# A change to a kernel

A Trainium2 kernel in Tile. Each change is traced through the code before it is run; then its result is given, and at the end why.

## The inputs

From the reference program:

~~~python
D_MODEL = 2048
BATCH = 1
SEQ = 256
DEPTH = 1
DEC_BATCH = 8
DEC_SEQ = 4
PAST_LEN = 2048
PAGE_SIZE = 128
GDN_HEADS = 8
GDN_DK = 128
GDN_DV = 128
GDN_WIDTH = GDN_HEADS * GDN_DV
CONV_WIDTH = 4
CONV_CH = GDN_HEADS * (2 * GDN_DK + GDN_DV)
RET_HEADS = 8
RET_DK = 128
RET_DV = 128
RET_QK = RET_HEADS * RET_DK
RET_WIDTH = RET_HEADS * RET_DV
MIX_WIDTH = GDN_WIDTH + RET_WIDTH
N_IN = CONV_CH + GDN_WIDTH + 2 * GDN_HEADS + 2 * RET_QK + 2 * RET_WIDTH
A_COL_START = CONV_CH + GDN_WIDTH + GDN_HEADS
DECAY_PROJ_SCALE = 0.1
D_FF = 5632
MACARON_WEIGHT = 0.5
N_ADA = 9
CHUNK = 64
ROPE_BASE = 10000.0
NORM_EPS = 1e-6
L2_EPS = 1e-6
kernel_name = "hymba_gdn_retention_macaron_adaln_step"
_first_inputs = setup_inputs
_narrow_inputs = setup_inputs
~~~

The reference program's inputs, by name, type and shape:

~~~text
x_prompt: float32 [1, 256, 2048]
x_sample: float32 [8, 4, 2048]
state_gdn: float32 [1, 8, 8, 128, 128]
state_conv: float32 [1, 8, 3, 3072]
state_ret: float32 [1, 8, 8, 128, 128]
c_prompt: float32 [1, 2048]
c_sample: float32 [8, 2048]
w_ada: float32 [1, 2048, 18432]
b_ada: float32 [1, 18432]
norm_ffn1: float32 [1, 2048]
w1_gate: float32 [1, 2048, 5632]
w1_up: float32 [1, 2048, 5632]
w1_down: float32 [1, 5632, 2048]
norm_mix: float32 [1, 2048]
w_in: float32 [1, 2048, 8208]
conv_w: float32 [1, 4, 3072]
a_log: float32 [1, 8]
dt_bias: float32 [1, 8]
gdn_norm_w: float32 [1, 128]
ret_gn_w: float32 [1, 1024]
ret_gn_b: float32 [1, 1024]
w_out: float32 [1, 2048, 2048]
norm_ffn2: float32 [1, 2048]
w2_gate: float32 [1, 2048, 5632]
w2_up: float32 [1, 2048, 5632]
w2_down: float32 [1, 5632, 2048]
w_ada_final: float32 [2048, 4096]
b_ada_final: float32 [4096]
norm_final: float32 [2048]
~~~

## The kernel

This version passes the check below. Parts that the changes do not touch are left out, as marked.

~~~python
from contextlib import ExitStack
import numpy as np
import concourse.bacc as bacc
import concourse.bass as bass
import concourse.tile as tile
from concourse import bass_utils, mybir
F32 = mybir.dt.float32
F32R = mybir.dt.float32r
AF = mybir.ActivationFunctionType
ALU = mybir.AluOpType
AX = mybir.AxisListType
PSUM = bass.MemoryType.PSUM
P = 128
D = 2048
NC = D // P
SEQ = 256
NB = 8
NTS = 4
NS = NB * NTS
T = SEQ + NS
DFF = 5632
NF = DFF // P
H = 8
HG = 4
GK = 11
NG = NF // GK
EPS = 1e-6
XP = 3 + SEQ + NB * 7
XY = XP - 3
PAST = 2048
BIG = 1e30
def constants():
    r = np.arange(P)
    row, col = r[:, None], r[None, :]
# ... lines 35 to 41 stand in the diff
    c["mD"] = np.where(col < row, 0.0, BIG)
    c["mD4"] = np.where((col < row) & blk, 0.0, BIG)
    c["mT"] = np.where(row <= col, 0.0, -BIG)
    c["mT4"] = np.where((row <= col) & blk, 0.0, -BIG)
    c["neg1"] = -1.0 * ((row // 2 == col // 2) & (col < row))
    for m in (2, 4, 8, 16, 32, 64):
        j = np.arange(64)
        cc = (j // m) * 2 * m + m + j % m
        c[f"z{m}"] = 1.0 * ((row // (2 * m) == cc[None, :] // (2 * m)) & (row % (2 * m) < m))
    hh = r // NS
    c["oneh"] = 1.0 * (hh[:, None] == np.arange(HG)[None, :])
# ... lines 53 to 62 left out
    dtr = np.where(row <= col, np.exp(np.maximum(col - row, 0)[None] * lg[:, None, None]), 0.0) * sc
# ... lines 64 to 77 left out
CONST, DTR = constants()
# ... lines 79 to 83 left out
CW = _o
PRM = [("cT", NC * 9), ("bias", 11 * NC), ("gain", 4 * NC), ("conv_w", 24 * 4), ("hist", 24 * 24),
       ("gnw", 1), ("rgw", 8), ("rgb", 8), ("alog", 18), ("dtb", 18), ("wba", NC * 16)]
POFF = {}
_o = 0
for _k, _n in PRM:
# ... lines 90 to 96 stand in the diff
        self.tasks = []
# ... lines 98 to 104 stand in the diff
            if t[0] <= self.slot:
# ... lines 106 to 112 stand in the diff
        while self.tasks:
            self.pump()
LAG = 3
def build(tc, a):
    nc = tc.nc
    es = ExitStack()
    pool = lambda name, bufs=1, **kw: es.enter_context(tc.tile_pool(name=name, bufs=bufs, **kw))
    cp = pool("cp")
    raw = pool("raw", 4)
# ... lines 122 to 124 left out
    nrm = pool("nrm", 2)
    acc = pool("acc", 3, space=PSUM)
    pada = pool("pada", 1, space=PSUM)
    mp = pool("mp", 4, space=PSUM)
# ... lines 129 to 137 stand in the diff
        o, n = POFF[name]
        return prm[:, o:o + n]
    ident = cp.tile([P, P], F32, name="ident")
    cst = cp.tile([P, CW - P], F32, name="cst")
    xd = drp.tile([P, NC, T], F32, name="xd")
    ones1 = cp.tile([P, 1], F32, name="ones1")
    V.memset(ones1, 1.0)
    mhalf = cp.tile([P, 4], F32, name="mhalf")
    G.memset(mhalf, -0.5)
# ... lines 147 to 152 stand in the diff
    gain = pv("gain").rearrange("p (s b) -> p s b", s=4)
    def bc(ap, shape):
        return ap.to_broadcast(shape)
    def b4(ap):
        return ap.rearrange("p (b t) -> p b t", t=NTS)
    res = {}
    def ada_tile(ps, k, w, n):
        for c in range(4):
            E.matmul(ps[32 * c:32 * c + 32, :n], cS[:, k, :], w[:, n * c:n * c + n],
                     start=(k == 0), stop=(k == NC - 1), skip_group_check=True, tile_position=(0, 32 * c))
    def ada_turn(ps, n):
        s = adar.tile([P, 512], F32, name="adas")
        S.activation(s[:, :n], ps[:, :n], AF.Copy, scale=0.5)
        tp = mp.tile([P, 512], F32, name="mp")
        for j in range(n // P):
            E.transpose(tp[:, P * j:P * j + P], s[:, P * j:P * j + P], ident)
        return tp[:, :n].rearrange("p (j c m) -> p j c m", c=4, m=32)
# ... lines 170 to 178 left out
    class Seg:
        def __init__(self, seg, kind, gi=0):
            self.seg, self.kind, self.gi = seg, kind, gi
# ... lines 182 to 192 left out
    class Feed:
        def __init__(self, items):
            self.q = items
            self.i = 0
            self.cur = None
            self.debt = 0.0
            self.ahead = []
# ... lines 200 to 202 left out
                w = raw.tile([P, D], F32, name="raw")
                nc.sync.dma_start(out=w, in_=a["wada"][SEGPOS[self.q[s][0]], k])
                self.ahead.append(w)
        def tick(self, rate):
            self.debt += rate
            while self.debt >= 1.0:
                self.debt -= 1.0
                self.one()
        def one(self):
            if self.i >= len(self.q) * NC:
                return
            s, k = divmod(self.i, NC)
            if k == 0:
                self.cur = Seg(*self.q[s])
            if not self.ahead:
                self.load()
            self.cur.step(k, self.ahead.pop(0))
            self.i += 1
        def until(self, nseg):
            while self.i < min(nseg, len(self.q)) * NC:
                self.one()
    def wsplit(r, k0, k1):
        n = (k1 - k0) * P
        hi = hilo.tile([P, 8 * P], F32R, name="whi")
        lo = hilo.tile([P, 8 * P], F32R, name="wlo")
        src = r[:, k0 * P:k1 * P]
# ... lines 229 to 251 stand in the diff
    TOK = ((0, 128, 0, 0), (128, 128, 0, 128), (160, 32, 96, 256))
# ... lines 253 to 263 stand in the diff
                src = self.ss if j == NC - 2 else sq
                for t, (c, n, w, o) in enumerate(TOK):
                    E.matmul(self.ps[:, t:t + 1], src[:, c:c + P], ones1, start=(j == NC - 2 and t == 0),
                             stop=(j == NC - 1), skip_group_check=True)
        def rows(self):
            s2 = nrm.tile([P, 3], F32, name="s2")
            V.tensor_scalar(s2, self.ps[:, :3], 1.0 / D, EPS, op0=ALU.mult, op1=ALU.add)
            r = nrm.tile([P, 3], F32, name="r")
            G.tensor_tensor(r, s2, mhalf[:, :3], ALU.pow)
            rb = mp.tile([P, 512], F32, name="mp")
            for t, (c, n, w, o) in enumerate(TOK):
                E.matmul(rb[:, o:o + n], r[:, t:t + 1].to_broadcast([P, P]), ident[:, w:w + n],
                         start=True, stop=True, skip_group_check=True)
# ... lines 277 to 299 stand in the diff
            hi = hH[:, j, :SEQ]
            S.activation(hi, t, AF.Identity, bias=B[:, j, 0:1])
            V.scalar_tensor_tensor(hL[:, j, :SEQ], t, B[:, j, 0:1], hi.bitcast(F32), ALU.add, ALU.subtract)
# ... lines 303 to 309 stand in the diff
        t = nrm.tile([P, NB, NTS], F32, name="rs")
        V.tensor_tensor(t, b4(ps[:, SEQ:T]), bc(g[:, j, 1:9].unsqueeze(2), [P, NB, NTS]), ALU.mult)
        V.tensor_tensor(b4(xT[:, j, SEQ:]), b4(x0[:, SEQ:]), t, ALU.add)
    class Ffn:
        def __init__(self, wd, gseg, feed, es):
            self.fp = es.enter_context(tc.tile_pool(name="ffn", bufs=2))
            self.wd, self.gseg, self.feed = wd, gseg, feed
        def acts(self):
            return (self.fp.tile([P, GK, T], F32R, name="aH"), self.fp.tile([P, GK, T], F32R, name="aL"))
        def act(self, pg, pu, aH, aL, i):
            th = self.fp.tile([P, T], F32, name="th")
            S.activation(th, pg[:, :T], AF.Tanh, scale=0.5)
            t1 = self.fp.tile([P, T], F32, name="t1")
            V.scalar_tensor_tensor(t1, th, 1.0, pg[:, :T], ALU.add, ALU.mult)
            V.tensor_tensor(t1, t1, pu[:, :T], ALU.mult)
            split(aH[:, i], aL[:, i], t1)
        def gate_up(self, wg, wu, rate):
            aH, aL = self.acts()
            for i in range(GK):
                pg = block(wg[i], NC, hH, hL)
                self.feed.tick(rate)
                pu = block(wu[i], NC, hH, hL)
# ... lines 332 to 338 stand in the diff
                    nxt.load()
                ps = block(self.wd[g, j], GK, aH, aL)
                self.feed.tick(rate)
# ... lines 342 to 350 stand in the diff
            nxt = f.gate_up(wg[s], wu[s], rates[0] if g == 1 else rates[1])
            if g == 1:
                f.feed.until(1)
# ... lines 354 to 360 stand in the diff
    feed = Feed([(2, "GQ"), (4, "A", 1), (3, "B")])
# ... lines 362 to 431 stand in the diff
    norm_to_h(nm, res[4], res[3])
    feed2 = Feed([(8, "GQ"), (10, "A", 3), (9, "B")])
    nm = mixer(tc, a, locals())
    feed = feed2
    for _ in range(2):
        feed.one()
    norm_to_h(nm, res[7], res[6])
# ... lines 439 to 459 stand in the diff
    V, S, G, E = nc.vector, nc.scalar, nc.gpsimd, nc.tensor
    pv, bc, mp, acc, xT, hH, hL = (L[k] for k in ("pv", "bc", "mp", "acc", "xT", "hH", "hL"))
    ident, ones1, mhalf, feed, res = (L[k] for k in ("ident", "ones1", "mhalf", "feed", "res"))
    block, split, residual, side, b4 = (L[k] for k in ("block", "split", "residual", "side", "b4"))
    es = ExitStack()
    c1 = es.enter_context(tc.tile_pool(name="mc", bufs=1))
    w2 = es.enter_context(tc.tile_pool(name="mw", bufs=2))
    w1 = es.enter_context(tc.tile_pool(name="mw1", bufs=1))
    cst = L["cst"]
# ... lines 469 to 480 stand in the diff
    rgw = sm.tile([P, 16], F32, name="rgw")
    o0 = POFF["rgw"][0]
    V.tensor_scalar(rgw, L["prm"][:, o0:o0 + 16], 0.5, None, op0=ALU.mult)
    def mm(out, lhsT, rhs, start=True, stop=True):
        E.matmul(out, lhsT, rhs, start=start, stop=stop, skip_group_check=True)
# ... lines 486 to 489 left out
    def bc2(ap, n):
        return bc(ap.unsqueeze(1), [P, 2, n])
# ... lines 492 to 495 left out
    pba = acc.tile([P, 512], F32, name="acc")
# ... lines 497 to 505 left out
        ba = w2.tile([16, T], F32, name="xp")
# ... lines 507 to 526 left out
        V.tensor_scalar(beta, th, 0.5, 0.5, op0=ALU.mult, op1=ALU.add)
        betah = t18("betah")
        V.tensor_scalar(betah, beta, 0.5, None, op0=ALU.mult)
# ... lines 530 to 537 left out
        V.tensor_scalar(ww, ee, 1.0, None, op0=ALU.add)
# ... lines 539 to 546 left out
        V.tensor_scalar(y, y, 0.0, None, op0=ALU.max)
# ... lines 548 to 632 left out
    def gdn_norm(o, eq):
        on = w2.tile([P, P], F32, name="on", bufs=3)
        ss = w2.tile([P, 1], F32, name="oss")
        S.activation(on, o, AF.Square, accum_out=ss)
# ... lines 637 to 639 left out
        V.tensor_scalar(on, o, r, None, op0=ALU.mult)
        return on
    def ret_norm(o):
# ... lines 643 to 646 left out
        r0 = w2.tile([P, 1], F32, name="rv0")
        V.tensor_scalar(r0, mv[:, 1:2], EPS, None, op0=ALU.add)
        r = w2.tile([P, 1], F32, name="rv1")
        G.tensor_tensor(r, r0, mhalf[:, :1], ALU.pow)
        on = w2.tile([P, P], F32, name="on", bufs=3)
        V.tensor_scalar(on, o, mv[:, 0:1], r, op0=ALU.subtract, op1=ALU.mult)
        return on
    grp = {}
# ... lines 655 to 675 stand in the diff
            V.scalar_tensor_tensor(y, xp[:, i:i + XY], cw[:, bi, i:i + 1], y, ALU.mult, ALU.add)
        t = xp[:, :XY]
        S.activation(t, y, AF.Tanh, scale=0.5)
        V.scalar_tensor_tensor(dst, t[:, :SEQ], 1.0, y[:, :SEQ], ALU.add, ALU.mult)
        st = t[:, SEQ + 3:XY]
        sy = y[:, SEQ + 3:XY]
        n7 = (NB - 1) * 7
        s7 = lambda ap: ap[:, :n7].rearrange("p (b s) -> p b s", s=7)[:, :, 0:4]
        V.scalar_tensor_tensor(sdst[:, 0:NB - 1], s7(st), 1.0, s7(sy), ALU.add, ALU.mult)
        V.scalar_tensor_tensor(sdst[:, NB - 1], st[:, n7:n7 + 4], 1.0, sy[:, n7:n7 + 4], ALU.add, ALU.mult)
    def gate(ps, dst, sdst):
        t = w1.tile([P, T], F32, name="ct")
        S.activation(t, ps[:, :T], AF.Tanh, scale=0.5)
# ... lines 689 to 711 stand in the diff
        for n in ("q", "k"):
            sq[n] = w2.tile([P, SEQ], F32, name="gsq")
            S.activation(sq[n], f[n], AF.Square)
        yield 2
        pr = bank()
        for c, col in enumerate(cols):
            mm(pr[:, P * c:P * c + P], sc["g18"][:, col:col + 1].to_broadcast([P, P]), cc("tri"))
        for i in range(4):
            mm(pr[:, 2 * P + i:2 * P + i + 1], sq["qk"[i // 2]][:, ch[i % 2]], ones1)
        eq, brk, bh, nb = token_scalars(pr[:, 2 * P:2 * P + 4], 2, slice(h, h + 9, 8))
        d0, d1 = decays(pr, cols, cc("mD"), cc("mT"))
# ... lines 723 to 765 left out
        qs = w2.tile([P, P], F32, name="qs")
# ... lines 767 to 787 left out
        V.scalar_tensor_tensor(mix[:, h, ch[1]], p3[:, :P], gnw, f["z"][:, ch[1]], ALU.mult, ALU.mult)
    order = [("sg", "gs", 0), ("sr", "rs", 0), ("sg", "gs", 1), ("sr", "rs", 1)]
    states = {}
    def load_state(n, hh):
        src, _, g = order[n]
        s = w2.tile([P, NB, P], F32, name="st8", bufs=4)
        nc.sync.dma_start(out=s, in_=a[src][g * HG + hh])
        states[n, hh] = s
    def reload_task(n):
        yield 16
# ... lines 798 to 810 stand in the diff
        yield
    def state_update(kd, vn, sts, glf, n):
        _, dst, g = order[n]
        for q in range(2):
            vb = w1.tile([P, 4, P], F32, name="vb")
            for b in range(4):
                V.tensor_scalar(vb[:, b], vn, cc("bsel")[:, 4 * q + b:4 * q + b + 1], None, op0=ALU.mult)
            yield
            for hh in range(HG):
                r = slice(NS * hh, NS * hh + NS)
                pu = bank()
                mm(pu, kd[r], vb[r].rearrange("p b e -> p (b e)"))
                glf(sts[hh][:, 4 * q:4 * q + 4], pu.rearrange("p (b e) -> p b e", b=4), hh, q)
                if hh % 2:
                    yield
                if q:
                    nc.gpsimd.dma_start(out=a[dst][g * HG + hh], in_=sts[hh])
        if n + 1 < len(order):
            side.add(reload_task(n + 1))
    def grp3(ap):
        return ap.rearrange("p (h n) -> p h n", h=HG)
    def gdn_group(g):
# ... lines 833 to 840 stand in the diff
        S.activation(sq, gt["kq"], AF.Square)
        yield 2
        pr = bank()
        mm(pr[:, :P], sc["g18"][:, col:col + 1].to_broadcast([P, P]), cc("tri4"))
        mm(pr[:, P:P + 1], sq[:, 1], ones1)
        mm(pr[:, P + 1:P + 2], sq[:, 0], ones1)
        eq, brk, bh, nb = token_scalars(pr[:, P:P + 2], 1, slice(col, col + 1))
        d0, d1 = decays(pr, [col], cc("mD4"), cc("mT4"))
        yield
        pk = bank()
        mm(pk[:, :P], kS, kS)
        mm(pk[:, P:2 * P], kS, qS)
# ... lines 853 to 857 left out
        V.tensor_tensor(Tn[:, 0], Lm[:, 0], cc("neg1"), ALU.mult)
        V.tensor_tensor(Tn[:, 0], Tn[:, 0], ident, ALU.add)
        V.tensor_tensor(d1[:, 0], pk[:, P:2 * P], d1[:, 0], ALU.mult)
        kd = w1.tile([P, P], F32, name="kdS")
        bv = w1.tile([P, P], F32, name="bvS")
# ... lines 863 to 870 stand in the diff
        E.transpose(pt[:, :P], sk[:, :P], ident)
        E.transpose(pt[:, P:2 * P], sk[:, P:], ident)
        V.scalar_tensor_tensor(bv, pt[:, :P], nb[:, 0:1], bv, ALU.mult, ALU.add)
        qs = w1.tile([P, P], F32, name="qsS")
        V.tensor_scalar(qs, pt[:, P:2 * P], sc["egc"][:, col:col + 1], None, op0=ALU.mult)
        yield
        pn = bank()
        mm(pn[:, :P], Tt[:, 0], bv)
        vn = w1.tile([P, P], F32, name="vnS")
        S.activation(vn, pn[:, :P], AF.Copy)
        yield
        po = bank()
        mm(po[:, :P], d1[:, 0], vn)
# ... lines 884 to 889 stand in the diff
                               ALU.mult, ALU.mult)
        yield
        def upd(s, pu, hh, q):
            for b in range(4):
                i = g * 32 + hh * NB + 4 * q + b
                V.scalar_tensor_tensor(s[:, b], s[:, b], sc["glS"][:, i:i + 1], pu[:, b], ALU.mult, ALU.add)
        yield from state_update(kd, vn, sts, upd, n)
    cosT, sinT = cc("cos"), cc("sin")
    def rotary(ps, dst, sdst):
        t = w1.tile([P, T], F32, name="ct")
        u = w1.tile([P, T], F32, name="cy")
# ... lines 901 to 905 left out
    def ret_head(h):
        g, hh = divmod(h, HG)
        gt = group("R", g)
        cs = slice(NS * hh, NS * hh + NS)
        f = {}
        for n, i, w in (("k", 1, 0), ("q", 0, 1)):
            f[n] = w1.tile([P, SEQ], F32, name="r" + n)
            ps = block(a["win"][32 + 8 * i + h], NC, hH, hL)
            feed.tick(RATE)
            rotary(ps, f[n], gt["kq"][:, w, cs])
        f["v"] = w1.tile([P, SEQ], F32, name="rv")
        ps = block(a["win"][48 + h], NC, hH, hL)
# ... lines 918 to 929 stand in the diff
        G.tensor_tensor(mix[:, 8 + h, c], y, z, ALU.mult)
    def ret_task(h, f):
        dt = w2.tile([P, P], F32, name="dtr")
        nc.gpsimd.dma_start(out=dt, in_=a["dtr"][h])
        yield 4
        pk = bank()
        for c in range(2):
            mm(pk[:, P * c:P * c + P], f["k"][:, ch[c]], f["q"][:, ch[c]])
# ... lines 938 to 960 left out
        qs = w2.tile([P, P], F32, name="qs")
        V.tensor_scalar(qs, p1[:, :P], cc("qdr")[:, h:h + 1], None, op0=ALU.mult)
        V.tensor_tensor(qs, qs, p1[:, P:2 * P], ALU.add)
        V.scalar_tensor_tensor(St, St, float(np.exp(P * LG[h])), p1[:, 2 * P:3 * P], ALU.mult, ALU.add)
        nc.gpsimd.dma_start(out=a["rp"][h], in_=St)
        on1 = ret_norm(qs)
        yield
        while "gate" not in f:
            yield 1
        p2 = bank()
        E.transpose(p2[:, :P], on0, ident)
        ret_out(p2[:, :P], h, ch[0], f["z"][:, ch[0]])
        yield 4
# ... lines 974 to 988 stand in the diff
        E.transpose(pk[:, 2 * P:3 * P], vS, ident)
        pT = w2.tile([P, 2, P], F32, name="d1")
        V.tensor_tensor(pT[:, 0], pk[:, :P], dtr4[:, g], ALU.mult)
        kd = w1.tile([P, P], F32, name="kdS")
# ... lines 993 to 1000 stand in the diff
        o = w1.tile([P, P], F32, name="qsS")
        V.tensor_scalar(o, pt[:, :P], cc("qdr4")[:, g:g + 1], None, op0=ALU.mult)
# ... lines 1003 to 1008 stand in the diff
        wv, bv = rgw[:, g * HG:g * HG + HG], rgw[:, 8 + g * HG:8 + g * HG + HG]
        V.tensor_tensor(grp3(y), grp3(p3[:, :P]), bc(wv.unsqueeze(2), [P, HG, NS]), ALU.mult)
        V.tensor_tensor(grp3(y), grp3(y), bc(bv.unsqueeze(2), [P, HG, NS]), ALU.add)
        V.tensor_tensor(mix[:, 8 + g * HG:8 + g * HG + HG, SEQ:], grp3(y), grp3(gt["z"]), ALU.mult)
        yield
        def upd(s, pu, hh, q):
            V.scalar_tensor_tensor(s, s, float(np.exp(NTS * LG[g * HG + hh])), pu, ALU.mult, ALU.add)
        yield from state_update(kd, vt, sts, upd, n)
    for kind, i in ORDER:
        if (kind, i) == ("G", 2):
            side.add(reload_task(0))
        if kind in "GR":
            (gdn_head if kind == "G" else ret_head)(i)
        else:
            side.add((gdn_group if kind == "sG" else ret_group)(i))
# ... lines 1024 to 1054 stand in the diff
           ("sg", (H, P, NB, P)), ("sr", (H, P, NB, P))]
    outs = [("yT", (P, NC * T)), ("gp", (H, P, P)), ("gs", (H, P, NB, P)), ("rp", (H, P, P)),
            ("rs", (H, P, NB, P)), ("cv", (P, 24 * 27))]
    return ins, outs
def pack(x_prompt, x_sample, state_gdn, state_conv, state_ret, c_prompt, c_sample,
         w_ada, b_ada, norm_ffn1, w1_gate, w1_up, w1_down, norm_mix, w_in, conv_w, a_log, dt_bias,
         gdn_norm_w, ret_gn_w, ret_gn_b, w_out, norm_ffn2, w2_gate, w2_up, w2_down,
         w_ada_final, b_ada_final, norm_final):
    n = lambda v: np.asarray(v)
    ca = lambda v: np.ascontiguousarray(v)
    x = np.concatenate([n(x_prompt).reshape(SEQ, D), n(x_sample).reshape(NS, D)], 0)
    xT = x.T.reshape(NC, P, T).transpose(1, 0, 2).reshape(P, NC * T)
    c9 = np.concatenate([n(c_prompt), n(c_sample)], 0)
    cT = c9.T.reshape(NC, P, 9).transpose(1, 0, 2).reshape(P, NC * 9)
    ch = lambda v: n(v).reshape(-1, P).T
    wi = n(w_in)[0]
# ... lines 1071 to 1077 stand in the diff
    hr = np.repeat(np.arange(HG), NS)
    def by18(v):
        v = n(v)[0]
        return np.concatenate([np.broadcast_to(v, (P, H)), np.broadcast_to(v, (P, H)),
                               v[hr][:, None], v[HG + hr][:, None]], 1)
    prm = {
        "cT": cT,
        "bias": np.concatenate([ch(b_ada), ch(b_ada_final)], 1),
        "gain": np.concatenate([ch(norm_ffn1), ch(norm_mix), ch(norm_ffn2), ch(norm_final)], 1),
        "conv_w": n(conv_w)[0].reshape(4, 24, P).transpose(2, 1, 0).reshape(P, 96),
        "hist": n(state_conv)[0].reshape(NB, 3, 24, P).transpose(3, 2, 0, 1).reshape(P, 24 * 24),
        "gnw": ch(gdn_norm_w), "rgw": ch(ret_gn_w), "rgb": ch(ret_gn_b),
        "alog": by18(a_log), "dtb": by18(dt_bias),
        "wba": wi[:, o1:o2].reshape(NC, P, 16).transpose(1, 0, 2).reshape(P, NC * 16),
    }
# ... lines 1093 to 1109 stand in the diff
def unpack(r):
    y = r["yT"].reshape(P, NC, T).transpose(2, 1, 0).reshape(T, D)
    cv = r["cv"].reshape(P, 24, 9, 3).transpose(2, 3, 1, 0).reshape(9, 3, 24 * P)
    ca = np.ascontiguousarray
    return (ca(y[:SEQ][None]), ca(y[SEQ:].reshape(NB, NTS, D)),
            r["gp"].reshape(1, 1, H, P, P), ca(cv[:1][None]), r["rp"].reshape(1, 1, H, P, P),
            ca(r["gs"].transpose(2, 0, 1, 3)[None]), ca(cv[1:][None]), ca(r["rs"].transpose(2, 0, 1, 3)[None]))
def kernel(**inputs):
    nc = bacc.Bacc("TRN2", target_bir_lowering=False, num_devices=1)
    ins, outs = dims()
    aps = {k: nc.dram_tensor(k, s, F32, kind="ExternalInput").ap() for k, s in ins}
# ... lines 1121 to 1125 left out
    res = bass_utils.run_bass_kernel_spmd(nc, [pack(**inputs)], core_ids=[0])
    r = {k: np.asarray(res.results[0][k]) for k, _ in outs}
    return unpack(r)
~~~

## The check

Each version is built for the chip and then run in the instruction-level simulator with its race detector on. The run must end, and the outputs must be finite and agree with the reference within bounds. A version can fail by a data race, a semaphore race, a deadlock, NaN or inf, wrong values, a read of memory that it has not written, or a refusal by the build. The simulator fills memory that was never written with NaN and refuses most reads of bytes that still belong to an earlier tile. Tile gives a tile its slot at its first write; tiles of one tag take their slots in the order in which the code first writes them, while other ready work may be reordered; a deadlock over slots is found when the kernel is built.

## Change 1, to the kernel above

~~~diff
--- before.py
+++ after.py
@@ -35,7 +35,6 @@
     blk = (row // NTS) == (col // NTS)
     c = {}
     c["ident"] = np.eye(P)
-    c["ones"] = np.ones((P, P))
     c["tri"] = (row <= col) * 1.0
     c["tri4"] = (row <= col) * blk * 1.0
     c["bd4"] = blk * 1.0
@@ -90,7 +89,7 @@
     POFF[_k] = (_o, _n)
     _o += _n
 PW = _o
-KORD = [0, 1, 2, 3, 8, 9, 10, 11, 4, 5, 6, 7, 12, 13, 14, 15]
+PW0 = NC * 9 + 15 * NC
 LG = [float(np.log1p(-(2.0 ** (-5.0 - h)))) for h in range(H)]
 class Side:
     def __init__(self):
@@ -98,7 +97,6 @@
         self.slot = 0
     def add(self, gen):
         self.tasks.append([self.slot, gen])
-        print('ADD', gen.__name__, gen.gi_frame.f_locals.get('h',gen.gi_frame.f_locals.get('g',gen.gi_frame.f_locals.get('n'))), self.slot, len(self.tasks))
     def pump(self):
         self.slot += 1
         for t in self.tasks:
@@ -106,7 +104,6 @@
                 try:
                     t[0] = self.slot + (next(t[1]) or LAG)
                 except StopIteration:
-                    print('END', t[1].__name__, t[2:], self.slot)
                     self.tasks.remove(t)
                 return
     def drain(self):
@@ -129,9 +126,11 @@
     V, S, G, E = nc.vector, nc.scalar, nc.gpsimd, nc.tensor
     side = Side()
     prm = cp.tile([P, PW], F32, name="prm")
-    cT = cp.tile([P, NC, 9], F32, name="cT")
-    nc.sync.dma_start(out=cT, in_=a["prm"][:, :NC * 9].rearrange("p (k m) -> p k m", m=9))
+    nc.sync.dma_start(out=prm[:, :PW0], in_=a["prm"][:, :PW0])
     xT = cp.tile([P, NC, T], F32, name="xT")
+    for q in range(4):
+        nc.scalar.dma_start(out=xT[:, 4 * q:4 * q + 4],
+                            in_=a["xT"][:, 4 * q * T:4 * (q + 1) * T].rearrange("p (k t) -> p k t", t=T))
     hH = cp.tile([P, NC, T], F32R, name="hH")
     hL = cp.tile([P, NC, T], F32R, name="hL")
     def pv(name):
@@ -147,6 +146,7 @@
     cS = cp.tile([P, NC, 32], F32, name="cS")
     G.memset(cS, 0.0)
     cth = nrm.tile([P, NC, 9], F32, name="hx", bufs=3)
+    cT = pv("cT").rearrange("p (k m) -> p k m", m=9)
     S.activation(cth, cT, AF.Tanh, scale=0.5)
     V.scalar_tensor_tensor(cS[:, :, 0:9], cth, 1.0, cT, ALU.add, ALU.mult)
     bias = pv("bias").rearrange("p (s b) -> p s b", s=11)
@@ -229,23 +229,34 @@
         S.activation(hi[:, :n], src, AF.Copy)
         V.tensor_tensor(lo[:, :n], src, hi[:, :n].bitcast(F32), ALU.subtract)
         return hi, lo
-    def wload(src, nk):
-        r = raw.tile([P, NC * P], F32, name="raw")
-        nc.sync.dma_start(out=r[:, :nk * P], in_=src)
-        return [(k0, min(nk, k0 + 8)) + wsplit(r, k0, min(nk, k0 + 8)) for k0 in range(0, nk, 8)]
     def three(ps, h_, l_, xh, xl, first, last):
         E.matmul(ps[:, :T], h_, xh, start=first, stop=False)
         E.matmul(ps[:, :T], h_, xl, start=False, stop=False)
         E.matmul(ps[:, :T], l_, xh, start=False, stop=last)
         side.pump()
-    def block(src, nk, xh, xl, order=None):
+    def block_steps(src, nk, xh, xl, pauses=()):
         ps = acc.tile([P, 512], F32, name="acc")
-        for k0, k1, hi, lo in wload(src, nk):
-            for i in range(k0, k1):
-                o = (i - k0) * P
-                k = order[i] if order else i
-                three(ps, hi[:, o:o + P], lo[:, o:o + P], xh[:, k], xl[:, k], i == 0, i == nk - 1)
+        r = raw.tile([P, NC * P], F32, name="raw")
+        nc.sync.dma_start(out=r[:, :nk * P], in_=src)
+        parts = {}
+        if not pauses:
+            parts = {k0: wsplit(r, k0, min(nk, k0 + 8)) for k0 in range(0, nk, 8)}
+        for k in range(nk):
+            if k in pauses:
+                yield
+            if k % 8 == 0:
+                hi, lo = parts[k] if k in parts else wsplit(r, k, min(nk, k + 8))
+            o = k % 8 * P
+            three(ps, hi[:, o:o + P], lo[:, o:o + P], xh[:, k], xl[:, k], k == 0, k == nk - 1)
         return ps
+    def finish(gen):
+        while True:
+            try:
+                next(gen)
+            except StopIteration as e:
+                return e.value
+    def block(src, nk, xh, xl):
+        return finish(block_steps(src, nk, xh, xl))
     def split(hi, lo, x):
         S.activation(hi, x, AF.Copy)
         V.tensor_tensor(lo, x, hi.bitcast(F32), ALU.subtract)
@@ -253,11 +264,12 @@
     class Norm:
         def __init__(self):
             self.ss = nrm.tile([P, T], F32, name="ss", bufs=1)
-        def add(self, j):
+            self.pre = []
+        def add(self, j, eng=None):
             sq = self.ss if j == 0 else nrm.tile([P, T], F32, name="hx", bufs=3)
             S.activation(sq, xT[:, j], AF.Square)
             if 0 < j < NC - 1:
-                G.tensor_tensor(self.ss, self.ss, sq, ALU.add)
+                (eng or G).tensor_tensor(self.ss, self.ss, sq, ALU.add)
             if j >= NC - 2:
                 if j == NC - 2:
                     self.ps = mp.tile([P, 512], F32, name="mp")
@@ -277,23 +289,24 @@
             rs = nrm.tile([P, NS], F32, name="rBs", bufs=1)
             V.tensor_copy(rs, rb[:, SEQ:T])
             return rb, rs
-    def spread(ap, q):
-        return bc(ap[:, 4 * q:4 * q + 4, 1:9].unsqueeze(3), [P, 4, NB, NTS])
+    def spread(ap, k0, k1):
+        return bc(ap[:, k0:k1, 1:9].unsqueeze(3), [P, k1 - k0, NB, NTS])
     def q4(ap):
         return ap.rearrange("p k (b t) -> p k b t", t=NTS)
-    def sample_h(rs, q, A, B):
-        t = nrm.tile([P, 4, NS], F32, name="hs")
-        js = slice(4 * q, 4 * q + 4)
-        G.tensor_tensor(q4(t), q4(xT[:, js, SEQ:]), spread(A, q), ALU.mult)
-        G.tensor_tensor(t, t, bc(rs.unsqueeze(1), [P, 4, NS]), ALU.mult)
-        G.tensor_tensor(q4(t), q4(t), spread(B, q), ALU.add)
+    def sample_pre(k0, k1, A):
+        t = nrm.tile([P, 4, NS], F32, name="hs", bufs=4)[:, :k1 - k0]
+        G.tensor_tensor(q4(t), q4(xT[:, k0:k1, SEQ:]), spread(A, k0, k1), ALU.mult)
         return t
-    def h_quarter(rb, rs, q, A, B):
-        js = slice(4 * q, 4 * q + 4)
-        t = sample_h(rs, q, A, B)
-        S.activation(hH[:, js, SEQ:], t, AF.Copy)
-        G.tensor_tensor(hL[:, js, SEQ:], t, hH[:, js, SEQ:].bitcast(F32), ALU.subtract)
-        for j in range(4 * q, 4 * q + 4):
+    def sample_post(t, rs, k0, k1, B):
+        G.tensor_tensor(t, t, bc(rs.unsqueeze(1), [P, k1 - k0, NS]), ALU.mult)
+        G.tensor_tensor(q4(t), q4(t), spread(B, k0, k1), ALU.add)
+    def h_chunks(rb, rs, k0, k1, A, B, pre=None):
+        t = sample_pre(k0, k1, A) if pre is None else pre
+        sample_post(t, rs, k0, k1, B)
+        hi = hH[:, k0:k1, SEQ:]
+        G.tensor_copy(hi, t)
+        G.tensor_tensor(hL[:, k0:k1, SEQ:], t, hi.bitcast(F32), ALU.subtract)
+        for j in range(k0, k1):
             t = nrm.tile([P, T], F32, name="hx", bufs=3)
             t = t[:, :SEQ]
             V.scalar_tensor_tensor(t, xT[:, j, :SEQ], A[:, j, 0:1], rb[:, :SEQ], ALU.mult, ALU.mult)
@@ -303,7 +316,7 @@
     def norm_to_h(nm, A, B):
         rb, rs = nm.rows()
         for q in range(4):
-            h_quarter(rb, rs, q, A, B)
+            h_chunks(rb, rs, 4 * q, 4 * q + 4, A, B, nm.pre[q])
     def residual(ps, j, g, x0=None):
         x0 = xT[:, j] if x0 is None else x0
         V.scalar_tensor_tensor(xT[:, j, :SEQ], ps[:, :SEQ], g[:, j, 0:1], x0[:, :SEQ], ALU.mult, ALU.add)
@@ -332,7 +345,7 @@
                 self.feed.tick(rate)
                 self.act(pg, pu, aH, aL, i)
             return aH, aL
-        def down(self, g, aH, aL, rate, nm=None, nxt=None):
+        def down(self, g, aH, aL, rate, nm=None, nxt=None, aseg=None, spill=False):
             for j in range(NC):
                 if nxt and j == NC - 3:
                     nxt.load()
@@ -342,9 +355,11 @@
                 residual(ps, j, res[self.gseg])
                 if nm is not None:
                     nm.add(j)
-                if nxt:
+                    if j % 4 == 3:
+                        nm.pre.append(sample_pre(j - 3, j + 1, res[aseg]))
+                if nxt and spill:
                     nc.gpsimd.dma_start(out=xd[:, j], in_=xT[:, j])
-    def groups(f, first, wg, wu, off, rates, after=None):
+    def groups(f, first, wg, wu, off, rates, after, aseg):
         acts = first
         for g in range(1, NG):
             s = slice(g * GK - off, g * GK - off + GK)
@@ -354,7 +369,7 @@
             f.down(g - 1, *acts, rates[2])
             acts = nxt
         nm = Norm()
-        f.down(NG - 1, *acts, rates[2], nm, after)
+        f.down(NG - 1, *acts, rates[2], nm, after, aseg, off > 0)
         f.feed.until(3)
         return nm
     fs = ExitStack()
@@ -362,70 +377,81 @@
     ff = Ffn(a["wd1"], 2, feed, fs)
     A1 = adar.tile([P, NC, 9], F32, name="ada_A", tag="ada_A")
     B1 = adar.tile([P, NC, 9], F32, name="ada_B", tag="ada_B")
-    class Quarter:
-        def __init__(self, q):
-            self.q, self.k = q, 0
+    class Piece:
+        def __init__(self, n):
+            self.k0, self.k1 = PIECES[n]
+            self.n, self.i, self.w = n, 0, self.k1 - self.k0
+            self.per = 8 // self.w
         def one(self):
-            if self.k >= 8:
+            if self.i >= NC // self.per:
                 return
-            if self.k == 0:
+            if self.i == 0:
                 self.ps = pada.tile([P, 512], F32, name="pada")
             w = raw.tile([P, D], F32, name="raw")
-            nc.sync.dma_start(out=w, in_=a["wadaq"][self.q, self.k])
-            for i in range(2):
-                ada_tile(self.ps, 2 * self.k + i, w[:, 1024 * i:1024 * i + 1024], 256)
-            self.k += 1
+            nc.sync.dma_start(out=w, in_=a["wadaq"][PIECE0[self.n] + self.i])
+            c = D // self.per
+            for i in range(self.per):
+                ada_tile(self.ps, self.per * self.i + i, w[:, c * i:c * i + c], c // 4)
+            self.i += 1
         def finish(self):
-            while self.k < 8:
+            while self.i < NC // self.per:
                 self.one()
-            tp = ada_turn(self.ps, 256)
-            b = slice(4 * self.q, 4 * self.q + 4)
+            tp = ada_turn(self.ps, D // self.per // 4)
+            b = slice(self.k0, self.k1)
             ada_out(A1[:, b], tp[:, :, 0:2], bias[:, 1, b], gain[:, 0, b])
             ada_out(B1[:, b], tp[:, :, 2:4], bias[:, 0, b], None)
-    qs = [Quarter(q) for q in range(4)]
-    for _ in range(4):
-        qs[0].one()
-    nc.scalar.dma_start(out=xT, in_=a["xT"].rearrange("p (k t) -> p k t", t=T))
+    pieces = [Piece(n) for n in range(len(PIECES))]
+    pieces[0].one()
     nc.scalar.dma_start(out=ident, in_=a["cst"][:, :P])
-    nc.scalar.dma_start(out=prm, in_=a["prm"])
     nm = Norm()
     for j in range(NC):
-        nm.add(j)
+        nm.add(j, V)
     rb, rs = nm.rows()
     rB = ff.fp.tile([P, T], F32, name="rB", bufs=1)
     V.tensor_copy(rB, rb[:, :T])
     pG = ff.fp.tile([P, GK, T], F32, name="aH")
     pU = ff.fp.tile([P, GK, T], F32, name="aL")
-    for q in range(4):
-        qs[q].finish()
-        h_quarter(rB, rs, q, A1, B1)
-        if q == 3:
+    part = [pG, pU]
+    off = 0
+    for n, (k0, k1) in enumerate(PIECES):
+        nk = k1 - k0
+        pieces[n].finish()
+        h_chunks(rB, rs, k0, k1, A1, B1)
+        last = n == len(PIECES) - 1
+        if last:
             aH, aL = ff.acts()
-            nc.gpsimd.dma_start(out=cst, in_=a["cst"][:, P:])
-        for i in range(GK):
+        per = 4 // nk
+        for i0 in range(0, GK, per):
+            m = min(per, GK - i0)
             r = raw.tile([P, D], F32, name="raw")
-            nc.sync.dma_start(out=r[:, :1024], in_=a["w1q"][q, i])
-            hi, lo = wsplit(r, 0, 8)
-            pp = []
-            for w in range(2):
-                ps = acc.tile([P, 512], F32, name="acc")
-                for k in range(4):
-                    o = (4 * w + k) * P
-                    three(ps, hi[:, o:o + P], lo[:, o:o + P], hH[:, 4 * q + k], hL[:, 4 * q + k], k == 0, k == 3)
-                dst = (pG, pU)[w][:, i]
-                if q == 0:
-                    S.activation(dst, ps[:, :T], AF.Copy)
-                else:
-                    V.tensor_tensor(dst, ps[:, :T], dst, ALU.add)
-                pp.append(dst)
-            if q < 3:
-                if i % 4 != 3:
-                    qs[q + 1].one()
+            c = 2 * nk * P
+            src = a["w1q"][off + i0 * P * c:off + (i0 + m) * P * c].rearrange("(i p c) -> p i c", p=P, c=c)
+            nc.sync.dma_start(out=r[:, :m * c].rearrange("p (i c) -> p i c", c=c), in_=src)
+            hi, lo = wsplit(r, 0, 2 * nk * m)
+            for i in range(i0, i0 + m):
+                for w in range(2):
+                    ps = acc.tile([P, 512], F32, name="acc")
+                    for k in range(nk):
+                        o = (2 * nk * (i - i0) + nk * w + k) * P
+                        three(ps, hi[:, o:o + P], lo[:, o:o + P], hH[:, k0 + k], hL[:, k0 + k], k == 0, k == nk - 1)
+                    dst = part[w][:, i]
+                    if n == 0:
+                        S.activation(dst, ps[:, :T], AF.Copy)
+                    else:
+                        V.tensor_tensor(dst, ps[:, :T], dst, ALU.add)
+                if last:
+                    ff.act(pG[:, i], pU[:, i], aH, aL, i)
+            if not last:
+                for _ in range(m if i0 % 4 != 3 else 0):
+                    pieces[n + 1].one()
             else:
-                feed.tick(0.7)
-                ff.act(*pp, aH, aL, i)
+                feed.tick(0.7 * m)
+        off += GK * P * 2 * nk * P
+        if n == 1:
+            nc.gpsimd.dma_start(out=prm[:, PW0:], in_=a["prm"][:, PW0:])
+    nc.gpsimd.dma_start(out=cst, in_=a["cst"][:, P:])
     feed = Feed([(5, "G"), (7, "A", 2), (6, "B")])
-    nm = groups(ff, (aH, aL), a["wg1"], a["wu1"], GK, (0.45, 0.3, 0.32), feed)
+    nm = groups(ff, (aH, aL), a["wg1"], a["wu1"], GK, (0.45, 0.3, 0.32), feed, 4)
     fs.close()
     for _ in range(2):
         feed.one()
@@ -439,21 +465,23 @@
     fs = ExitStack()
     ff = Ffn(a["wd2"], 8, feed, fs)
     first = ff.gate_up(a["wg2"], a["wu2"], 0.4)
-    nm = groups(ff, first, a["wg2"], a["wu2"], 0, (0.4, 0.3, 0.32))
+    nm = groups(ff, first, a["wg2"], a["wu2"], 0, (0.4, 0.3, 0.32), None, 10)
     fs.close()
     A, B = res[10], res[9]
     rb, rs = nm.rows()
-    with tc.tile_pool(name="fin", bufs=2) as fin:
+    with tc.tile_pool(name="fin", bufs=4) as fin:
         for q in range(4):
-            js = slice(4 * q, 4 * q + 4)
             y = fin.tile([P, 4, T], F32, name="y")
-            t = sample_h(rs, q, A, B)
+            t = nm.pre[q]
+            sample_post(t, rs, 4 * q, 4 * q + 4, B)
             G.tensor_copy(y[:, :, SEQ:], t)
             for j in range(4 * q, 4 * q + 4):
                 o = y[:, j - 4 * q, :SEQ]
                 V.scalar_tensor_tensor(o, xT[:, j, :SEQ], A[:, j, 0:1], rb[:, :SEQ], ALU.mult, ALU.mult)
                 S.activation(o, o, AF.Identity, bias=B[:, j, 0:1])
-            nc.sync.dma_start(out=a["yT"][:, 4 * q * T:(4 * q + 4) * T].rearrange("p (k t) -> p k t", t=T), in_=y)
+                if j % 2:
+                    nc.sync.dma_start(out=a["yT"][:, (j - 1) * T:(j + 1) * T].rearrange("p (k t) -> p k t", t=T),
+                                      in_=y[:, j % 4 - 1:j % 4 + 1])
     es.close()
 def mixer(tc, a, L):
     nc = tc.nc
@@ -469,12 +497,11 @@
     def cc(name):
         o, n = COFF[name]
         return cst[:, o - P:o - P + n]
-    ones = cc("ones")
+    ones = ones1.to_broadcast([P, P])
     hist = pv("hist").rearrange("p (k b) -> p k b", k=24)
     cw = pv("conv_w").rearrange("p (k j) -> p k j", k=24)
     xd = L["xd"]
     mix = xT
-    cvo = c1.tile([P, 24, 27], F32, name="cvo")
     sm = c1
     gnw = sm.tile([P, 1], F32, name="gnw")
     V.tensor_scalar(gnw, pv("gnw"), 0.5, None, op0=ALU.mult)
@@ -655,21 +682,21 @@
     def group(kind, g):
         key = (kind, g)
         if key not in grp:
-            t = {}
+            t = {"heads": 0, "gates": 0}
             t["kq"] = w1.tile([P, 2, P], F32, name=f"kq{kind}")
             t["v"] = w1.tile([P, P], F32, name=f"v{kind}")
             t["z"] = w1.tile([P, P], F32, name=f"z{kind}")
             grp[key] = t
         return grp[key]
-    def conv(ps, bi, dst, sdst):
+    def conv(ps, bi, dst, sdst, cvo):
         xp = w2.tile([P, XP], F32, name="xp")
         G.memset(xp[:, 0:3], 0.0)
         xs = xp[:, 3 + SEQ:].rearrange("p (b s) -> p b s", s=7)
         G.tensor_copy(xs[:, :, 0:3], hist[:, bi].rearrange("p (b s) -> p b s", s=3))
         S.activation(xp[:, 3:3 + SEQ], ps[:, :SEQ], AF.Copy)
         S.activation(xs[:, :, 3:7], b4(ps[:, SEQ:T]), AF.Copy)
-        G.tensor_copy(cvo[:, bi, 0:3], xp[:, SEQ:SEQ + 3])
-        G.tensor_copy(cvo[:, bi, 3:27].rearrange("p (b s) -> p b s", s=3), xs[:, :, 4:7])
+        G.tensor_copy(cvo[:, 0:3], xp[:, SEQ:SEQ + 3])
+        G.tensor_copy(cvo[:, 3:27].rearrange("p (b s) -> p b s", s=3), xs[:, :, 4:7])
         y = w1.tile([P, XY], F32, name="cy")
         V.tensor_scalar(y, xp[:, 0:XY], cw[:, bi, 0:1], None, op0=ALU.mult)
         for i in range(1, 4):
@@ -689,23 +716,28 @@
         V.scalar_tensor_tensor(dst, t[:, :SEQ], 1.0, ps[:, :SEQ], ALU.add, ALU.mult)
         V.scalar_tensor_tensor(sdst, t[:, SEQ:], 1.0, ps[:, SEQ:T], ALU.add, ALU.mult)
     ch = [slice(0, P), slice(P, SEQ)]
+    cvd = a["cv"].rearrange("p (i h n) -> p h i n", i=3, h=H)
     def gdn_head(h):
         g, hh = divmod(h, HG)
         gt = group("G", g)
         cs = slice(NS * hh, NS * hh + NS)
         f = {}
+        cvo = w2.tile([P, 3, 27], F32, name="cvo")
         for n, i in (("k", 1), ("q", 0), ("v", 2)):
             f[n] = w2.tile([P, SEQ], F32, name="f" + n)
             ps = block(a["win"][8 * i + h], NC, hH, hL)
             feed.tick(RATE)
             sd = gt["v"] if n == "v" else gt["kq"][:, 0 if n == "k" else 1]
-            conv(ps, 8 * i + h, f[n], b4(sd[:, cs]))
+            conv(ps, 8 * i + h, f[n], b4(sd[:, cs]), cvo[:, i])
+        gt["heads"] += 1
         f["z"] = w2.tile([P, SEQ], F32, name="zs")
+        nc.gpsimd.dma_start(out=cvd[:, h], in_=cvo)
         side.add(gdn_task(h, f))
         ps = block(a["win"][24 + h], NC, hH, hL)
         feed.tick(RATE)
         gate(ps, f["z"], gt["z"][:, cs])
         f["gate"] = True
+        gt["gates"] += 1
     def gdn_task(h, f):
         cols = [h, 8 + h]
         sq = {}
@@ -798,13 +830,16 @@
         for hh in range(HG):
             load_state(n, hh)
             yield 4
-    def state_products(kq, sts, sk):
+    def state_products(n, gt, sk):
         pk = bank()
         pkv = two(pk[:, :2 * P])
+        kq = gt["kq"]
         for hh in range(HG):
+            while gt["heads"] <= hh or (n, hh) not in states:
+                yield 2
             for b in range(NB):
                 r0 = NS * hh + NTS * b
-                mm(pkv[:, :, r0:r0 + NTS], sts[hh][:, b], kq[:, :, r0:r0 + NTS])
+                mm(pkv[:, :, r0:r0 + NTS], states[n, hh][:, b], kq[:, :, r0:r0 + NTS])
                 if b % 2:
                     yield 1
         S.activation(sk, pk[:, :2 * P], AF.Copy)
@@ -833,8 +868,8 @@
         gt = grp["G", g]
         col = 16 + g
         n = 2 * g
-        while (n, HG - 1) not in states:
-            yield 2
+        sk = w1.tile([P, 2 * P], F32, name="skq")
+        yield from state_products(n, gt, sk)
         sts = [states[n, hh] for hh in range(HG)]
         kS, qS, vS = gt["kq"][:, 0], gt["kq"][:, 1], gt["v"]
         sq = w2.tile([P, 2, P], F32, name="gsq")
@@ -863,8 +898,6 @@
         S.activation(kd, pk[:, 2 * P:3 * P], AF.Copy, scale=sc["kdec"][:, col:col + 1])
         V.tensor_scalar(bv, pk[:, 3 * P:], brk[:, 0:1], None, op0=ALU.mult)
         yield
-        sk = w1.tile([P, 2 * P], F32, name="skq")
-        yield from state_products(gt["kq"], sts, sk)
         Tt = w2.tile([P, 2, P], F32, name="Tt")
         yield from inverse(Lm[:, 0:1], Tn[:, 0:1], Tt[:, 0:1], 1, NTS)
         pt = bank()
@@ -884,6 +917,8 @@
         V.tensor_tensor(qs, qs, po[:, :P], ALU.add)
         on = gdn_norm(qs, eq[:, 0:1])
         yield 6
+        while gt["gates"] < HG:
+            yield 1
         p3 = bank()
         E.transpose(p3[:, :P], on, ident)
         V.scalar_tensor_tensor(mix[:, g * HG:g * HG + HG, SEQ:], grp3(p3[:, :P]), gnw, grp3(gt["z"]),
@@ -918,12 +953,14 @@
         feed.tick(RATE)
         S.activation(f["v"], ps[:, :SEQ], AF.Copy)
         S.activation(gt["v"][:, cs], ps[:, SEQ:T], AF.Copy)
+        gt["heads"] += 1
         f["z"] = w1.tile([P, SEQ], F32, name="rz")
         side.add(ret_task(h, f))
         ps = block(a["win"][56 + h], NC, hH, hL)
         feed.tick(RATE)
         gate(ps, f["z"], gt["z"][:, cs])
         f["gate"] = True
+        gt["gates"] += 1
     def ret_out(p, h, c, z):
         y = w2.tile([P, P], F32, name="on", bufs=3)
         V.tensor_scalar(y, p, rgw[:, h:h + 1], rgw[:, 8 + h:9 + h], op0=ALU.mult, op1=ALU.add)
@@ -974,15 +1011,15 @@
         p3 = bank()
         E.transpose(p3[:, :P], on1, ident)
         ret_out(p3[:, :P], h, ch[1], f["z"][:, ch[1]])
+    done = set()
     dtr4 = cc("dtr4").rearrange("p (g n) -> p g n", g=2)
     def ret_group(g):
         gt = grp["R", g]
         n = 2 * g + 1
-        while (n, HG - 1) not in states:
-            yield 2
+        sk = w1.tile([P, 2 * P], F32, name="skq")
+        yield from state_products(n, gt, sk)
         sts = [states[n, hh] for hh in range(HG)]
         kS, qS, vS = gt["kq"][:, 0], gt["kq"][:, 1], gt["v"]
-        yield 2
         pk = bank()
         mm(pk[:, :P], kS, qS)
         E.transpose(pk[:, P:2 * P], kS, ident)
@@ -993,8 +1030,7 @@
         vt = w1.tile([P, P], F32, name="vnS")
         V.tensor_scalar(kd, pk[:, P:2 * P], cc("kdr4")[:, g:g + 1], None, op0=ALU.mult)
         S.activation(vt, pk[:, 2 * P:3 * P], AF.Copy)
-        sk = w1.tile([P, 2 * P], F32, name="skq")
-        yield from state_products(gt["kq"], sts, sk)
+        yield
         pt = bank()
         E.transpose(pt[:, :P], sk[:, P:], ident)
         mm(pt[:, P:2 * P], pT[:, 0], vt)
@@ -1003,6 +1039,9 @@
         V.tensor_tensor(o, o, pt[:, P:2 * P], ALU.add)
         on = ret_norm(o)
         yield 6
+        while gt["gates"] < HG:
+            yield 1
+        done.add(g)
         p3 = bank()
         E.transpose(p3[:, :P], on, ident)
         y = w2.tile([P, P], F32, name="on", bufs=3)
@@ -1024,31 +1063,41 @@
     feed.until(1)
     nm = L["Norm"]()
     gt = res[5]
-    side_done = False
-    for n, j in enumerate(KORD):
-        if n == NC - HG:
-            side.drain()
+    for j in range(12):
         split(hH[:, j], hL[:, j], mix[:, j])
-    nc.gpsimd.dma_start(out=a["cv"], in_=cvo.rearrange("p k n -> p (k n)"))
+    first = [L["block_steps"](a["wout"][j], NC, hH, hL, (8, 12)) for j in range(3)]
+    for _ in range(2):
+        for b in first:
+            next(b)
+    while 1 not in done:
+        side.pump()
+    side.pump()
+    for j in range(12, NC):
+        split(hH[:, j], hL[:, j], mix[:, j])
     for j in range(NC):
         if j == NC - 3:
             feed.until(3)
             L["feed2"].load()
             L["feed2"].load()
-        ps = block(a["wout"][j], NC, hH, hL, KORD)
+        ps = L["finish"](first[j] if j < 3 else L["block_steps"](a["wout"][j], NC, hH, hL))
         feed.tick(RATE)
         x0 = w2.tile([P, T], F32, name="xp")
         nc.gpsimd.dma_start(out=x0, in_=xd[:, j])
         residual(ps, j, gt, x0)
         nm.add(j)
+        if j % 4 == 3:
+            nm.pre.append(L["sample_pre"](j - 3, j + 1, res[7]))
+    side.drain()
     es.close()
     return nm
 RATE = 0.61
-ORDER = [("G", 0), ("R", 0), ("G", 1), ("R", 1), ("G", 2), ("R", 2), ("G", 3), ("R", 3), ("sG", 0), ("G", 4),
-         ("sR", 0), ("R", 4), ("G", 5), ("R", 5), ("G", 6), ("R", 6), ("G", 7), ("sG", 1), ("R", 7), ("sR", 1)]
+ORDER = [("G", 0), ("G", 1), ("R", 0), ("G", 2), ("G", 3), ("R", 1), ("sG", 0), ("R", 2), ("sR", 0), ("G", 4),
+         ("R", 3), ("G", 5), ("G", 6), ("R", 4), ("G", 7), ("sG", 1), ("R", 5), ("R", 6), ("sR", 1), ("R", 7)]
+PIECES = [(0, 2), (2, 4), (4, 8), (8, 12), (12, 16)]
+PIECE0 = [0, 4, 8, 16, 24]
 SEGPOS = {2: 0, 4: 1, 3: 2, 5: 3, 7: 4, 6: 5, 8: 6, 10: 7, 9: 8}
 def dims():
-    ins = [("prm", (P, PW)), ("cst", (P, CW)), ("dtr", (H, P, P)), ("xT", (P, NC * T)), ("wada", (9, NC, P, D)), ("wadaq", (4, 8, P, D)), ("w1q", (4, GK, P, 1024)),
+    ins = [("prm", (P, PW)), ("cst", (P, CW)), ("dtr", (H, P, P)), ("xT", (P, NC * T)), ("wada", (9, NC, P, D)), ("wadaq", (32, P, D)), ("w1q", (GK * 2 * NC * P * P,)),
            ("wg1", (NF - GK, P, D)), ("wu1", (NF - GK, P, D)), ("wd1", (NG, NC, P, GK * P)),
            ("win", (64, P, D)), ("wout", (NC, P, D)),
            ("wg2", (NF, P, D)), ("wu2", (NF, P, D)), ("wd2", (NG, NC, P, GK * P)),
@@ -1071,7 +1120,6 @@
     o1 = 4096
     o2 = o1 + 16
     blocks = np.concatenate([wi[:, :o1], wi[:, o2:]], 1)
-    wo = n(w_out)[0].reshape(NC, P, D)[KORD].reshape(D, D)
     colt = lambda w: w.reshape(w.shape[0] // P, P, w.shape[1] // P, P).transpose(2, 1, 0, 3).reshape(
         w.shape[1] // P, P, w.shape[0])
     down = lambda w: w.reshape(NG, GK, P, NC, P).transpose(0, 3, 2, 1, 4).reshape(NG, NC, P, GK * P)
@@ -1093,17 +1141,22 @@
     wa = n(w_ada)[0].reshape(NC, P, 9, D)
     wf = n(w_ada_final).reshape(NC, P, 2, D)
     wada = np.stack([wa[:, :, k] if k < 9 else wf[:, :, k - 9] for k in SEGPOS], 0)
-    wq = np.stack([wa[:, :, 1], wa[:, :, 0]], 2).reshape(8, 2, P, 2, 4, 512)
-    wq = wq.transpose(4, 0, 2, 1, 3, 5).reshape(4, 8, P, D)
     g1, u1 = colt(n(w1_gate)[0]), colt(n(w1_up)[0])
-    w1q = np.stack([g1[:GK], u1[:GK]], 1).reshape(GK, 2, P, 4, 512).transpose(3, 0, 2, 1, 4).reshape(4, GK, P, 1024)
+    gu = np.stack([g1[:GK], u1[:GK]], 1).reshape(GK, 2, P, NC, P).transpose(0, 2, 1, 3, 4)
+    wq, w1q = [], []
+    for k0, k1 in PIECES:
+        c = (k1 - k0) * P
+        v = np.stack([wa[:, :, 1, k0 * P:k1 * P], wa[:, :, 0, k0 * P:k1 * P]], 2)
+        per = D // (2 * c)
+        wq.append(v.reshape(NC // per, per, P, 2 * c).transpose(0, 2, 1, 3).reshape(NC // per, P, D))
+        w1q.append(gu[:, :, :, k0:k1].reshape(-1))
     st = lambda s: n(s)[0].transpose(1, 2, 0, 3)
     return {
         "prm": ca(np.concatenate([prm[k] for k, _ in PRM], 1)),
         "cst": ca(np.concatenate([CONST[k] for k in CONST], 1)),
-        "dtr": DTR, "xT": ca(xT), "wada": ca(wada), "wadaq": ca(wq), "w1q": ca(w1q),
+        "dtr": DTR, "xT": ca(xT), "wada": ca(wada), "wadaq": ca(np.concatenate(wq, 0)), "w1q": ca(np.concatenate(w1q)),
         "wg1": ca(g1[GK:]), "wu1": ca(u1[GK:]), "wd1": ca(down(n(w1_down)[0])),
-        "win": ca(colt(blocks)), "wout": ca(colt(wo)),
+        "win": ca(colt(blocks)), "wout": ca(colt(n(w_out)[0])),
         "wg2": ca(colt(n(w2_gate)[0])), "wu2": ca(colt(n(w2_up)[0])), "wd2": ca(down(n(w2_down)[0])),
         "sg": ca(st(state_gdn)), "sr": ca(st(state_ret)),
     }
~~~

### Trace

1. Hunks in order.
 - The `ones` constant is dropped; `PW0` replaces `KORD`; the prints go.
 - `prm` loads in two parts, `xT` in four DMAs; `cT` becomes a view of `prm`.
 - `block` becomes the generator `block_steps` plus `finish` (tags `acc`, `raw`, `whi`, `wlo`).
 - `Norm` gains `pre` and `eng`; `sample_pre`/`sample_post`/`h_chunks` use tag `hs`, bufs 4.
 - `down`/`groups` gain `aseg` and `spill`.
 - `Piece` replaces `Quarter` (`pada`, `raw`, new `wadaq`, flat `w1q`).
 - The final output goes out in half-tiles.
 - `cvo` becomes a per-head tile; `heads`/`gates` counters appear; `state_products` runs earlier.
 - `done` replaces the drain before `wout`; three `wout` blocks start early; `ORDER` changes; the packing follows.

2. Is `prm` read before it is written? `PW0 = NC * 9 + 15 * NC` = 144 + 240 = 384, which is `cT` 144, `bias` 176 and `gain` 64. The startup reads only those. The rest comes with `prm[:, PW0:]` at `n == 1`, ahead of the mixer in code, so Tile orders its readers. Closed.

3. `Piece` by hand. For (0,2): `w` 2, `per` 4, 4 loads, `c` = 512, column tile n = 128. A and B together need 2·2·128 = 512 columns, as packed by `D // (2 * c)` with c = 256, giving 4. For (4,8): `per` 2, 8 loads, n = 256. Starts 0, 4, 8, 16, 24 total 32, the size in `dims`. `ada_turn` with n = 128 gives j = 1, c = 4; chunk equals c. The body of `ada_out` is left out; its calls already served j = 2 with two c's, and other segments at other shapes. Extra `one()` calls (11 against 4 or 8 for pieces 1 and 2, 9 against 8 for pieces 3 and 4) return at `if self.i >= NC // self.per`. The single `pada` slot is read by `finish` of piece n before piece n+1's first write.

4. `w1q`: `gu` is (GK, P, 2, NC, P), and a slice flattens to rows of c = 2·nk·128. For nk = 2, `per` = 2, i0 = 0, m = 2: 2·512 = 1024 floats; `wsplit(r, 0, 8)` fits the 8·P tile; offset `2 * nk * (i - i0) + nk * w + k` reaches 7. Last trip i0 = 10, m = 1: 4 blocks. For nk = 4, m = 1: 8 blocks. `off` advances by GK·P·c; the sum is GK·2·NC·P·P. Matches.

5. New operands. `G.tensor_copy(hi, t)` writes an F32R SBUF tile from F32; GpSimd already wrote F32R through the `hL` subtraction, and nothing here is in PSUM. `ones1.to_broadcast([P, P])` is a step-0 matmul operand, like `r[:, t:t + 1].to_broadcast([P, P])` in `rows`. The lines that use `ones` are left out.

6. Does `res[aseg]` exist at the first `sample_pre`? First FFN: 0.7·11 = 7.7, then 22·0.45 = 9.9, down 16·0.32 = 5.12, 6.6, 5.12, 6.6: 41 steps before the last down, and segment 4 completes at 32. Second FFN: 2 + 8.8 + 8.8 + 5.12 + 6.6 + 5.12 + 6.6 = 43, above 32. Mixer: 2 + 64·0.61 = 41 before `wout`, so `res[7]` is there. Each `sample_pre` follows the residuals of its four chunks in code, and four `hs` slots hold the four pending tiles.

7. Three blocks open at once: can slots deadlock? `acc` has exactly 3; the side tasks take their tiles from `bank()`, whose body is left out; the visible `mp` uses are apart from `acc`. Three `raw` tiles fit in 4, and `ahead` is empty until `NC - 3`. After the second round each generator keeps its `hi, lo` from k = 8. The `hilo` buffer count is left out. Suppose it is 2: the third block's split then needs the first block's k = 12..15 matmuls. Those need `hH[:, 12..15]`, which depend on the side tasks and not on the third block; ready work may be reordered, so no cycle shows. The resumed generator at k = 12 keeps its `hi`, since 12 % 8 is not 0. Each block has its own bank, so no `first_mm` clears another's bits; the Trainium skill's PSUM page limits that clear to one bank.

8. Are `mix` chunks 0..11 finished when `for j in range(12)` reads them without a drain? If not, stale `xT` would be used. The pump serves the oldest ready task, one step per slot, 16 slots a block. G7's task is added before its own gate block, then R5, R6 and R7 follow: 16 + 192 = 208 slots. Its steps are about 25 at lag 3, near 75 slots. `sG1` (chunks 4..7) has 192 slots; its visible steps are 16 products and about a dozen others, below 100. `sR0` (chunks 8..11) needs R3's heads, 300-odd slots earlier. R3's task is added right after those heads are counted. Left-out yields keep this an estimate, but margins are about twofold.

9. Chunks 12..15: `while 1 not in done` covers the samples; `done.add(g)` sits in the same step as the `mix` write, since no `yield` stands between. Is R7's own `ret_task` covered? It is added before the gate block: 16 pumps there, then 3·8 + 3·4 = 36, at least 52 in all. Visible yields are 4, 3, the `yield 1` poll for the gate and 4, and a few hidden ones at 3; about 30 slots. Competing `sR1` steps come at most one per slot, and most waits are 3 or more. Likely finished, though no line asserts it.

10. Waiting inside `state_products` polls with `yield 2`, and `heads` reaches 4 in the main code. `pk` stays open over R3's or R7's blocks; that holds one `mp` bank of four, and `sR0` cannot write its own until `reload_task(1)`, which follows `sG0`'s update. So one such bank is held at a time. The `kqG` slot: `sG0` has R2's 64 slots before G4's first sample write, against some 16–40 for its products. Later reads would at least delay that write.

11. Outputs: `cvd` maps bi = 8·i + h as `cvo[:, i]` does. `y` halves j-1..j are written before each DMA. `spill` is true for `off = GK`, so `xd` is still stored. `wout` is packed in natural order and read with natural k. `side.drain()` runs before `es.close()`.

12. Weighing: no step found a certain fault. The riskiest access is the undrained read of `mix` by `split(hH[:, j], hL[:, j], mix[:, j])`; for the samples `while 1 not in done` closes it, for the heads the slot counts do. A failure, if any, would most likely be wrong values there, or a slot deadlock. A pass is forecast.

Verdict before the run: it passes the check (chance of passing: 79 in 100).

### Result

The version passed the check.

## Why change 1 passed

A near version read memory that it had not written, or went out of bounds:

~~~text
RuntimeError: Attempt to read data for sbuf tensor ada_A_105 (id: 16) accessed memory that's partially uninitialized
~~~

From that version to this one (the hunks that bear on the fault; 4 others are left out):

~~~diff
--- before.py
+++ after.py
@@ -290,24 +290,21 @@
             V.tensor_copy(rs, rb[:, SEQ:T])
             return rb, rs
-    def spread(ap, q):
-        return bc(ap[:, 4 * q:4 * q + 4, 1:9].unsqueeze(3), [P, 4, NB, NTS])
+    def spread(ap, k0, k1):
+        return bc(ap[:, k0:k1, 1:9].unsqueeze(3), [P, k1 - k0, NB, NTS])
     def q4(ap):
         return ap.rearrange("p k (b t) -> p k b t", t=NTS)
-    def sample_pre(q, A):
-        t = nrm.tile([P, 4, NS], F32, name="hs", bufs=4)
-        G.tensor_tensor(q4(t), q4(xT[:, 4 * q:4 * q + 4, SEQ:]), spread(A, q), ALU.mult)
+    def sample_pre(k0, k1, A):
+        t = nrm.tile([P, 4, NS], F32, name="hs", bufs=4)[:, :k1 - k0]
+        G.tensor_tensor(q4(t), q4(xT[:, k0:k1, SEQ:]), spread(A, k0, k1), ALU.mult)
         return t
-    def sample_post(t, rs, q, B):
-        G.tensor_tensor(t, t, bc(rs.unsqueeze(1), [P, 4, NS]), ALU.mult)
-        G.tensor_tensor(q4(t), q4(t), spread(B, q), ALU.add)
-    def h_quarter(rb, rs, k0, k1, A, B, pre=None):
-        q = k0 // 4
-        js = slice(4 * q, 4 * q + 4)
-        if k0 % 4 == 0:
-            t = pre or sample_pre(q, A)
-            sample_post(t, rs, q, B)
-            hi = hH[:, js, SEQ:]
-            G.tensor_copy(hi, t)
-            G.tensor_tensor(hL[:, js, SEQ:], t, hi.bitcast(F32), ALU.subtract)
+    def sample_post(t, rs, k0, k1, B):
+        G.tensor_tensor(t, t, bc(rs.unsqueeze(1), [P, k1 - k0, NS]), ALU.mult)
+        G.tensor_tensor(q4(t), q4(t), spread(B, k0, k1), ALU.add)
+    def h_chunks(rb, rs, k0, k1, A, B, pre=None):
+        t = sample_pre(k0, k1, A) if pre is None else pre
+        sample_post(t, rs, k0, k1, B)
+        hi = hH[:, k0:k1, SEQ:]
+        G.tensor_copy(hi, t)
+        G.tensor_tensor(hL[:, k0:k1, SEQ:], t, hi.bitcast(F32), ALU.subtract)
         for j in range(k0, k1):
             t = nrm.tile([P, T], F32, name="hx", bufs=3)
@@ -420,5 +417,5 @@
         nk = k1 - k0
         pieces[n].finish()
-        h_quarter(rB, rs, k0, k1, A1, B1)
+        h_chunks(rB, rs, k0, k1, A1, B1)
         last = n == len(PIECES) - 1
         if last:
~~~

The easiest place to break is the first trip of the startup loop, where the modulation arrives in pieces narrower than four chunks. With `PIECES[0] = (0, 2)`, `pieces[0].finish()` writes only `A1[:, b]` and `B1[:, b]` with `b = slice(self.k0, self.k1)`, chunks 0 and 1. The passing `h_chunks(rB, rs, k0, k1, A1, B1)` reads the same range through `spread(A, k0, k1)` and `spread(B, k0, k1)`, and `hi = hH[:, k0:k1, SEQ:]` fills just those two chunks. Piece 1 does the same for 2 and 3.

The near version called `h_quarter` with k0 = 0. There `k0 % 4 == 0` held, so `sample_pre(0, A)` took `4 * q:4 * q + 4`: chunks 0 to 3 of `A1`, of which 2 and 3 come only with `pieces[1].finish()`, one trip later. The message names `ada_A_105` as "partially uninitialized", which fits this read: half of the four chunks written. The later quarter-wide calls read whole ranges and give the same slices in both versions.

The deciding rule is the check's, seen in the message: for most reads, a tile's bytes must be written before they are read. The ranges come from the code.

On a chip. No chip run of this version is shown, and a pass in the simulator leaves that open.

The trace in hindsight. The reasons were partial: step 3 checked the pieces' sizes and step 6 asked whether `res[aseg]` exists, but no step compared the range `h_chunks` reads with the range `finish` had written to `A1`.

Step 6: "41 steps before the last down" omits one loop down; 7.7 + 9.9 + 6.6 + 6.6 + 3·5.12 = 46.16. Its "43" is likewise 48.16. Both still exceed 32.

Step 8: "300-odd slots earlier" is wrong: 16 for R3's gate block plus seven heads of 64 make 464.

Step 9: "most waits are 3 or more" does not hold for `sR1`, whose `state_products` has a `yield 1` after every second product, 16 in all.

Step 10: "R2's 64 slots" omits G4's own k block of 16, which runs before `conv` writes the samples; the count is 80.

Step 12: "for the samples `while 1 not in done` closes it" is wrong for chunks 0..11. That loop stands after their `split` and waits only for `sR1`, so for `sG1` and `sR0` only step 8's slot counts stand, and it gives none for `sG0`.

Steps 7, 8 and 9 rested on the left-out `hilo` count, `bank()` and hidden yields. The pass settles, for the simulator, the three open blocks and the undrained `mix` reads.

To carry over. When a fixed-width stage is cut into smaller pieces, compare, for the first piece, the slice each helper reads with the slice the producer has written by then, not just whether the tile exists.
